# A change to a kernel

A Trainium2 kernel in raw Bass. Each change is traced through the code before it is run; then its result is given, and at the end why.

## The inputs

From the reference program:

~~~python
D_MODEL = 1024
BATCH = 1
SEQ = 512
DEPTH = 2
CHUNK = 64
EPS = 1e-6
PLE_DIM = 256
D_FF = 2816
FFN_RES = 0.5
N_EVEN = (DEPTH + 1) // 2
N_ODD = DEPTH // 2
GLA_HEADS = 4
GLA_V = D_MODEL // 2
GLA_DV = GLA_V // GLA_HEADS
GLA_QK = GLA_V // 2
GLA_DK = GLA_QK // GLA_HEADS
GLA_RANK = 16
GLA_GATE_TEMP = 16.0
LRU_WIDTH = D_MODEL // 2
LRU_BLOCKS = 8
LRU_BW = LRU_WIDTH // LRU_BLOCKS
CONV_W = 4
LRU_C = 8.0
MIX0_SPLITS = [int(c) for c in np.cumsum([GLA_QK, GLA_QK, GLA_V, GLA_V, GLA_RANK, LRU_WIDTH])]
MIX0_COLS = 2 * GLA_QK + 2 * GLA_V + GLA_RANK + 2 * LRU_WIDTH
MIX0_OUT = GLA_V + LRU_WIDTH
HG_DK = 128
HG_HEADS = D_MODEL // HG_DK
HG_DV = 128
HG_K = HG_HEADS * HG_DK
HG_V = HG_HEADS * HG_DV
MIX1_SPLITS = [HG_K, 2 * HG_K, 2 * HG_K + HG_V]
MIX1_COLS = 2 * HG_K + 2 * HG_V
MLA_HEADS = 8
QK_NOPE_DIM = 64
QK_ROPE_DIM = 32
V_HEAD_DIM = 64
Q_LORA_RANK = 256
KV_LORA_RANK = 128
QK_HEAD_DIM = QK_NOPE_DIM + QK_ROPE_DIM
D_ATTN = MLA_HEADS * V_HEAD_DIM
def setup_inputs(seed=0):
    out = dict(first_inputs(seed))
    for name, value in second_inputs(seed + 1).items():
        if name != "x":
            out[name + "_2"] = value
    return out
def setup_inputs(seed=0):
    import zlib
    import numpy as np
    out = dict(_drawn_inputs(seed))
    spreads = {}
    factors = {'ple_norm': 4.833,
     'gla_gate_bias': 3.187,
     'gla_head_norm': 2.734,
     'lru_conv_b': 2.976,
     'lru_ba': 8.0,
     'lru_bx': 8.0,
     'hgrn_lb_logits': 8.0,
     'hgrn_head_norm': 2.746,
     'norm2_w_2': 2.731,
     'b_ada_2': 3.376,
     'q_a_norm_w_2': 8.0,
     'kv_a_norm_w_2': 8.0,
     'q_nope_norm_w_2': 8.0,
     'q_pe_norm_w_2': 8.0,
     'k_nope_norm_w_2': 8.0,
     'k_pe_norm_w_2': 8.0,
     'conv_b_2': 8.0,
     'd_skip_2': 3.068,
     'ssd_norm_w_2': 4.032}
    for name, (base, spread) in spreads.items():
        noise = np.random.default_rng([zlib.crc32(name.encode()), seed]).standard_normal(out[name].shape)
        drawn = base * np.exp(spread * noise) if base else spread * noise
        out[name] = __import__('jax').numpy.asarray(drawn.astype(out[name].dtype))
    for name, factor in factors.items():
        out[name] = (out[name] * factor).astype(out[name].dtype)
    return out
~~~

## The kernel

This version passes the check below. Parts that the changes do not touch are left out, as marked.

~~~python
import numpy as np
from contextlib import ExitStack
import concourse.bass as bass
from concourse import mybir
F32 = mybir.dt.float32
F32R = mybir.dt.float32r
I32 = mybir.dt.int32
ALU = mybir.AluOpType
ACT = mybir.ActivationFunctionType
AX = mybir.AxisListType
MUL, ADD, SUB, MAX, MIN = ALU.mult, ALU.add, ALU.subtract, ALU.max, ALU.min
D, S, NF, FT, EPS = 1024, 512, 2816, 22, 1e-6
# ... lines 13 to 29 left out
    def then_inc(self, sig, key, by=1):
        sig.count(key, by)
        self.engine.prev = (sig, key)
        if self.inst is not None:
            self.inst.then_inc(sig.sem, by)
class Engine:
    def __init__(self, e):
        self.e, self.seen, self.prev, self.side = e, {}, None, []
    def wait_ge(self, sig, key):
        if self.e is None:
            return
        v = sig.value[key]
        if self.seen.get(sig.sem.name, 0) < v:
            self.seen[sig.sem.name] = v
            self.e.wait_ge(sig.sem, v)
# ... lines 45 to 49 left out
    def dma(self, dst, src):
        return self.issue(lambda e: e.dma_start(dst, src))
# ... lines 52 to 62 left out
    def f(self, out, in_, func, **kw):
        return self.issue(lambda e: e.activation(out, in_, func, **kw))
class Vector(Engine):
    def tt(self, out, a, b, op):
        return self.issue(lambda e: e.tensor_tensor(out, a, b, op))
# ... lines 68 to 73 left out
    def copy(self, out, a):
        return self.issue(lambda e: e.tensor_copy(out, a))
# ... lines 76 to 83 left out
    def set(self, out, v):
        return self.issue(lambda e: e.memset(out, v))
# ... lines 86 to 89 left out
    def mm(self, out, l, r, start=True, stop=True):
        return self.issue(lambda e: e.matmul(out, l, r, start=start, stop=stop, skip_group_check=True))
# ... lines 92 to 111 left out
DEFERRED = ("ffn", "mix0", "mix1", "ple")
# ... lines 113 to 116 left out
def build(nc, I, out):
    with ExitStack() as ctx:
# ... lines 119 to 121 left out
        def sb(name, shape, dt=F32, alias=None):
            n = 4 * int(np.prod(shape[1:]))
            o = off[0] if alias is None else alias
            if alias is None:
                off[0] += n + (-n) % 32
            return place(name, shape, dt, o), o
        x, _ = sb("x", [128, 8, S])
        hh, o_h = sb("hh", [128, 8, S], F32R)
        hl, o_l = sb("hl", [128, 8, S], F32R)
        sp, _ = sb("sp", [128, 16, S], F32, o_h)
        ar, o_a = sb("ar", [128, 2 * FT, S])
        uh, _ = sb("uh", [128, FT, S], F32R, o_a)
        ul, _ = sb("ul", [128, FT, S], F32R, o_a + FT * S * 4)
        ch, _ = sb("ch", [128, 8, S], F32R, o_a)
        cl, _ = sb("cl", [128, 8, S], F32R, o_a + 8 * S * 4)
# ... lines 137 to 139 left out
        VT, _ = sb("VT", [128, 3 * 128])
        identr, _ = sb("ident", [128, 128], F32R)
        ident = identr[:, :].bitcast(F32)
        ones, _ = sb("ones", [128, 128])
        tri, _ = sb("tri", [128, 128])
        above, _ = sb("above", [128, 128], F32R)
        Z, _ = sb("Z", [128, 64])
        turns, _ = sb("turns", [128, 2, 4, 16])
        rowv, _ = sb("rowv", [128, 144])
        R, _ = sb("R", [128, S])
        sq = [sb(f"sq{i}", [128, S])[0] for i in range(2)]
        acc, _ = sb("acc", [128, S])
        T1 = [sb(f"T1{i}", [128, S])[0] for i in range(2)]
        X3, o_3 = sb("X3", [128, S], F32R)
        T3 = [sb("T30", [128, S], F32, o_3)[0], sb("T31", [128, S])[0]]
        adab, _ = sb("ada", [128, 424])
# ... lines 156 to 161 stand in the diff
            return ar[:, i, :] if n == 1 else ar[:, i:i + n, :]
        c_act = small[:, 0:8]
# ... lines 164 to 166 left out
        dskip = small[:, 46:54]
        one = small[:, 55:56]
# ... lines 169 to 174 stand in the diff
        f2 = t8[5]
        ident0, above0 = ar[:, 39, 0:128], ar[:, 39, 128:256]
        V = ar[:, 40, 0:384].rearrange("p (v n) -> p v n", v=3)
        tok4 = "p (b n) -> p b n"
        angle = ar[:, 41, 16:80].rearrange(tok4, b=4)
# ... lines 180 to 183 left out
        vec_in, misc_in, stored = [signal(f"vec_in{i}") for i in range(3)], signal("misc_in"), signal("stored")
        used = signal("weights_used")
        formed = signal("pe_formed")
        hi_split, lo_split, ada_summed = signal("hi_split"), signal("lo_split"), signal("ada_summed")
        emptied = [Emptied(ctx.enter_context(nc.semaphore(f"emptied{i}"))) for i in range(8)]
        hi_part, squared, curved = signal("hi_part"), signal("squared"), signal("curved")
        lo_part, x_new, summed, worked = signal("lo_part"), signal("x_new"), signal("summed"), signal("worked")
        pooled = signal("pooled")
# ... lines 192 to 277 left out
        def raw_view(n):
            kt, width, _ = chunks[n]
# ... lines 280 to 302 left out
        def vec(name, tile, src=None, n=None, pieces=None):
# ... lines 304 to 334 left out
        def vectors(queue, tile):
            for i, (t, dst, src) in enumerate(vec_moves):
                if t == tile:
                    last = i == 0 or all(m[0] != tile for m in vec_moves[i + 1:]) and tile != 1
# ... lines 339 to 352 left out
            def take(self, key, hold=False, freed=None):
                while self.turn % 8 in self.held:
                    self.turn += 1
                b = self.turn % 8
                self.turn += 1
                bank_of[key] = b
                if b in self.kept:
                    self.pe.wait_ge(*self.kept[b])
                if freed is None:
                    emptied[b].expect(key)
                self.kept[b] = freed or (emptied[b], key)
                if hold:
                    self.held.add(b)
                return psum[b]
# ... lines 367 to 374 left out
        def pe_program(e):
# ... lines 376 to 385 left out
            def weights(g):
                pe.wait_ge(hi_split, g)
                pe.wait_ge(lo_split, g)
                hi, lo, _ = split_views(g)
                return hi, lo
            def operand(key, k):
                pe.wait_ge(hi_part, (*key, k))
                pe.wait_ge(lo_part, (*key, k))
# ... lines 394 to 428 left out
            def by_token(s, name, first, key, w=512):
                bs = [banks.take((s, name, "tok", first, t), True) for t in range(4)]
                for q in range(4):
# ... lines 432 to 434 left out
                    for t, b in enumerate(bs):
                        r = slice(128 * t, 128 * t + 128)
                        for j in range(2):
# ... lines 438 to 440 left out
                            pe.mm(b[:, 0:w], hl[:, k, r], hi[:, j, :], False, False)
                            done = pe.mm(b[:, 0:w], hh[:, k, r], hi[:, j, :], False, k == 7)
                    done.then_inc(used, g)
                    pe.advance()
                for t in range(4):
# ... lines 446 to 454 stand in the diff
                for k in range(4):
# ... lines 456 to 464 stand in the diff
                for q in range(4):
                    g = G_of[(s, "T", q)]
# ... lines 467 to 482 left out
                pe.mm(row[:, 0:424], one.to_broadcast([128, 128]), adab[:, 0:424]).then_inc(formed, (s, "row"))
# ... lines 484 to 486 left out
            def opened(s, names):
# ... lines 488 to 493 left out
                for k in range(8):
                    operand((s, "h0"), k)
                    for a in range(2):
# ... lines 497 to 500 left out
                        if k == 2 and a == 0:
                            pe.wait_ge(pooled, ("rtok", s))
# ... lines 503 to 507 left out
                    if k == 3:
# ... lines 509 to 511 left out
                        pe.mm(b[:, 1:2], adab[:, 128:256], one).then_inc(formed, (s, "c"))
            def enter(s):
# ... lines 514 to 516 left out
                if s[0] in DEFERRED:
                    if s[0] == "ple":
                        praw = ar[:, 24:26, :].rearrange("p a n -> p (a n)").rearrange("p (b c) -> p b c", b=4)
                        pe.wait_ge(misc_in, (s, "in"))
                        for c in range(2):
                            b = banks.take((s, "pt", c), freed=(lo_part, (s, "p", c)))
                            for j in range(4):
                                done = pe.tr(b[:, 128 * j:128 * j + 128], praw[:, j, 128 * c:128 * c + 128], ident[:, :])
                            done.then_inc(formed, (s, "pt", c))
                    begin(s, names[:2], hh, hl, (s, "h"))
                    token_means(s)
                    if s == STAGES[0]:
# ... lines 529 to 536 stand in the diff
                        if at == (0, 2):
                            token_means(s)
                        if at == (1, 1):
                            pe.wait_ge(pooled, ("rtok", s))
                            along(("al", s), rtok)
# ... lines 542 to 795 left out
            def mix2(s, nxt):
# ... lines 797 to 873 left out
                def scores(hd):
# ... lines 875 to 880 left out
                    for q, b, o in ((0, pair, 0), (2, pair, 128), (3, None, 0), (1, None, 0)):
# ... lines 882 to 886 left out
                        pe.mm(b[:, o + 128 * q:o + n], identr[:, :], above[:, :], False, True).then_inc(formed, (s, "sc", hd, q))
# ... lines 888 to 910 left out
                def states():
                    ad = A(43)
                    xt = sp[:, 0:4, :]
                    xd = [sp[:, 4 + i, :] for i in range(4)]
                    W = [d.rearrange(tok4, b=4) for d in xd]
# ... lines 916 to 922 stand in the diff
                        for k in range(4):
                            c = 32 * a + 8 * k
                            done = pe.tr(b[:, c:c + 8], src[32:40, 128 * k:128 * k + 128], ident[32:40, 32:40])
# ... lines 926 to 932 stand in the diff
                        src = A(16 + t)
                        for k in range(4):
                            done = pe.tr(b[:, 128 * k:128 * k + 128], src[:, 128 * k:128 * k + 128], ident[:, :])
# ... lines 936 to 943 left out
                    def weigh(t):
                        pe.wait_ge(hi_part, (s, "ad"))
# ... lines 946 to 959 stand in the diff
                        b = banks.take((s, "y2", t))
                        pe.wait_ge(*left_of((s, "sn", 2)))
# ... lines 962 to 1011 left out
                    frame_means(2)
                    yield 1
# ... lines 1014 to 1019 stand in the diff
                        along((s, "al", g), sm[:, 4 * g:4 * g + 4])
                ssd = states()
                fill = iter(BETWEEN)
                def between():
                    name = next(fill, None)
                    if name:
                        product(s, name, hh, hl, h)
                    else:
                        next(ssd, 0)
                product(s, ("xb", 2), hh, hl, h)
# ... lines 1030 to 1044 left out
                for j in range(4):
                    b = banks.take((s, "cat", j), freed=(lo_part, (s, "c", j)))
                    pe.wait_ge(*left_of((s, "val", 7)))
                    for q in range(4):
                        done = pe.tr(b[:, 128 * q:128 * q + 128], A(12 + q)[:, 128 * j:128 * j + 128], ident[:, :])
# ... lines 1050 to 1052 left out
            def constants():
                b = banks.take("vt12")
                pe.wait_ge(vec_in[1], "all")
                pe.wait_ge(vec_in[2], "all")
# ... lines 1057 to 1063 stand in the diff
                for l in range(2):
                    for t in range(4):
                        done = pe.mm(b[:, 4 * l + t:4 * l + t + 1], ar[32:40, 43, 128 * t:128 * t + 128], col("d_skip", l)[32:40, :])
# ... lines 1067 to 1070 left out
            pe.wait_ge(curved, "ident")
# ... lines 1072 to 1079 left out
            pe.wait_ge(pooled, "consts")
            pe.tr(b[:, 0:32], V[0:32, 0, :], ident[0:32, 0:32]).then_inc(formed, "vt0")
# ... lines 1082 to 1088 left out
        def act_program(e):
            act = Scalar(e)
            mms = [o for o in order if o[0] == "mm"]
            at = [0]
            begun = set()
            def step(g):
                while at[0] < len(mms) and at[0] <= g + 2:
                    i = at[0]
                    at[0] += 1
                    hi, _, src = split_views(i)
# ... lines 1099 to 1101 left out
                    act.f(hi, src, ACT.Copy).then_inc(hi_split, i)
# ... lines 1103 to 1116 left out
            def square(s, t):
                act.wait_ge(*((x_new, (BEFORE[s], t)) if s in BEFORE else arrived(t)))
                if t == 0:
                    if s in BEFORE:
                        act.wait_ge(formed, means_before(s))
                    act.f(acc[:, :], x[:, 0, :], ACT.Square).then_inc(squared, (s, 0))
# ... lines 1123 to 1198 left out
                    act.f(R[:, :], ps(("al", s))[:, :], ACT.Copy).then_inc(left(("al", s)), ("al", s))
# ... lines 1200 to 1205 left out
                act.f(R[:, :], ps(("al", s))[:, :], ACT.Copy).then_inc(left(("al", s)), ("al", s))
# ... lines 1207 to 1285 left out
                act.f(R[:, :], ps(("al", s))[:, :], ACT.Copy).then_inc(left(("al", s)), ("al", s))
            def root(key, n):
# ... lines 1288 to 1470 left out
            def mix2(s, nxt):
# ... lines 1472 to 1485 left out
                act.f(A(12)[:, 0:424], ps((s, "row"))[:, 0:424], ACT.Copy).then_inc(left((s, "row")), (s, "row"))
# ... lines 1487 to 1492 left out
                    act.f(ch[:, c, :], ps((s, "tt", c))[:, :], ACT.Copy, scale=scale).then_inc(hi_part, (s, "a", c))
# ... lines 1494 to 1553 left out
                def heads_turned(hd):
                    K = A(11) if hd % 2 else T1[1][:, :]
                    act.wait_ge(formed, (s, "kt", hd))
                    act.f(K[0:64, :], ps((s, "kt", hd))[0:64, :], ACT.Copy, scale=kq[0:64, :]).then_inc(left((s, "kt", hd)), (s, "kt", hd))
# ... lines 1558 to 1573 left out
                def turn(hd):
                    for k in (0, 2):
# ... lines 1576 to 1579 left out
                        act.f(PT(hd, k), ps(key)[:, 0:512 - 128 * k], ACT.Copy).then_inc(left(key), key)
                def states():
                    als = T1[0][:, 64:160]
                    al = als[:, 0:32].rearrange("p (b h) -> p b h", b=4)
# ... lines 1584 to 1589 left out
                    def turned(t):
                        act.wait_ge(formed, (s, "xt", t))
                        act.f(Bt[t - 4], ps((s, "xt", t))[:, :], ACT.Copy).then_inc(left((s, "xt", t)), (s, "xt", t))
                    def weigh(t):
                        for hd in (2 * t, 2 * t + 1):
# ... lines 1595 to 1597 left out
                            W = xd[hd % 4].rearrange(tok4, b=4)
# ... lines 1599 to 1604 left out
                        act.f(E2[t % 2], ps((s, "e", t))[:, :], ACT.Exp, scale=-1.0).then_inc(left((s, "e", t)), (s, "e", t))
                    def frames(t):
                        act.wait_ge(worked, (s, "yg", t))
# ... lines 1608 to 1614 stand in the diff
                    yield 1
                    turned(4)
                    turned(5)
# ... lines 1618 to 1637 left out
                def between():
# ... lines 1639 to 1645 left out
                    else:
                        act.wait_ge(worked, (s, "conv", 7))
# ... lines 1648 to 1666 left out
                for j in range(4):
                    act.wait_ge(formed, (s, "cat", j))
                    part((s, "c", j), ps((s, "cat", j))[:, :], ch[:, j, :])
                    act.wait_ge(*(left_of((s, "al", j // 2)) if j % 2 else (worked, (s, "yn", j))))
# ... lines 1671 to 1673 left out
            def constants():
# ... lines 1675 to 1687 left out
                yield 1
                yield 1
                act.wait_ge(worked, "onelb")
# ... lines 1691 to 1696 stand in the diff
                act.f(turns[:, 1, :, :], angle, ACT.Sin).then_inc(curved, "sin")
                act.f(turns[:, 0, :, :], angle, ACT.Sin, scale=0.5).then_inc(curved, "half")
                act.own()
                act.f(turns[:, 0, :, :], turns[:, 0, :, :], ACT.Square).then_inc(curved, "half2")
                yield 1
            act.wait_ge(pooled, "ident")
            act.f(identr[:, :], ident0, ACT.Copy).then_inc(curved, "ident")
            act.wait_ge(pooled, "v0")
            vectors(act, 0)
            act.wait_ge(pooled, "above")
            act.f(above[:, :], above0, ACT.Copy).then_inc(curved, "above")
            for t in (1, 3, 5, 7):
                act.wait_ge(formed, ("xin", t))
                act.f(x[:, t, :], ps(("xin", t))[:, :], ACT.Copy).then_inc(curved, ("xin", t))
# ... lines 1711 to 1723 left out
        def dve_program(e):
            dve = Vector(e)
            at = [0]
            begun = set()
            def shifted(g, some=None):
                s, first = shift_of[g]
                n, _, _, t0, tn = shape[g]
                w, rows, o = (256, some, 24) if s[0] == "ffn2" else (424, range(t0, t0 + tn), 0)
                src = raw_view(n)
                dve.wait_ge(raw_in[n % RAW], n)
                for t in rows:
                    k = first + t
                    shift = mod[:, 48 * s[1] + o + k:48 * s[1] + o + k + 1]
                    if k == 0:
                        dve.wait_ge(*left_of(("ada", 47)))
                        if s[0] == "ffn2":
                            dve.wait_ge(formed, (("mix2", s[1]), "row"))
                        elif s[1]:
                            dve.wait_ge(formed, (("ffn2", 0), "c"))
                        dve.ts(adab[:, 0:w], src[:, t, 0:w], shift, MUL).then_inc(worked, (s, "shift", 0))
# ... lines 1744 to 1747 left out
            def step(g):
# ... lines 1749 to 1753 left out
                while at[0] < len(order):
# ... lines 1755 to 1758 left out
                    if o[0] == "mm":
                        hi, lo, src = split_views(o[1])
                        dve.wait_ge(hi_split, o[1])
                        dve.tt(lo, src, hi.bitcast(F32), SUB).then_inc(lo_split, o[1])
                    else:
                        _, i, n = o
                        src = raw_view(n)
# ... lines 1766 to 1769 left out
                        dve.ts(adab[:, 0:256], src[:, 0, :], c_act[:, 0:1], MUL).then_inc(worked, ("ada", i, 0))
# ... lines 1771 to 1784 left out
            def by_token(s, name, first):
                for q in range(4):
# ... lines 1787 to 1793 stand in the diff
                    if t == 1:
                        dve.ts(T1[0][:, :], acc[:, :], f2[:, 0:1], MUL, s2=EPS * EPS * D / 128, op1=ADD).then_inc(summed, (s, "f2", 0))
                    dve.own()
                    dve.stt(T1[0][:, :], sq[t % 2][:, :], f2[:, t:t + 1], T1[0][:, :], MUL, ADD).then_inc(summed, (s, "f2", t))
                dve.own()
                if t == 1:
                    dve.stt(acc[:, :], acc[:, :], EPS * D / 128, sq[1][:, :], ADD, ADD).then_inc(summed, (s, 1))
                else:
                    dve.wait_ge(summed, (s, t - 1))
                    dve.tt(acc[:, :], acc[:, :], sq[t % 2][:, :], ADD).then_inc(summed, (s, t))
            def norm_tile(s, t):
                name, i = {"ffn": lambda: ("ffn_norm", 16 * s[1] + 8 * s[2]), "mix0": lambda: ("mix_norm", 0),
                           "mix1": lambda: ("mix_norm", 8), "ple": lambda: ("ple_norm", 8 * s[1])}[s[0]]()
                dve.wait_ge(hi_part, (s, "h", t))
                dve.stt(hl[:, t, :], x[:, t, :], col(name, i + t), hh[:, t, :].bitcast(F32), MUL, SUB).then_inc(lo_part, (s, "h", t))
            def gained(nxt, t):
                s = normed_by(nxt)
                dve.wait_ge(hi_part, (s, "h0", t))
                dve.stt(hl[:, t, :], x[:, t, :], G[:, t:t + 1], hh[:, t, :].bitcast(F32), MUL, SUB).then_inc(lo_part, (s, "h0", t))
# ... lines 1813 to 1824 left out
            def modulated(s, sh, r, key=None):
                bufs = [T1[0], T1[1], T3[0], T3[1]]
                at_sh = 48 * s[1] + 8 * sh
                def low(t):
                    dve.wait_ge(hi_part, (s, "h", t))
                    dve.stt(hl[:, t, :], bufs[t % 4][:, :], mod[:, at_sh + t:at_sh + t + 1], hh[:, t, :].bitcast(F32), ADD,
                            SUB).then_inc(lo_part, (s, "h", t))
                for t in range(8):
                    if t > 3:
                        dve.wait_ge(lo_part, (s, "h", t - 4))
# ... lines 1835 to 1855 left out
                dve.copy(tk, ps(("tm", s))[:, 0:4]).then_inc(left(("tm", s)), ("tm", s))
# ... lines 1857 to 1971 left out
            def ple(s, nxt):
# ... lines 1973 to 1990 left out
                for k in range(8):
# ... lines 1992 to 1995 left out
                    dve.wait_ge(*left_of(("al", s)))
                    if k > 1:
                        dve.wait_ge(curved, (s, "g", k - 2))
                    dve.tt(T3[k % 2][:, :], ps((s, "gate", k))[:, :], R[:, :], MUL).then_inc(left((s, "gate", k)), (s, "gate", k))
# ... lines 2000 to 2008 left out
                if nxt[0] == "final":
                    step(G_of[(to, "T", 0)])
                    dve.wait_ge(formed, ("tm2", nxt))
                    dve.copy(r2, ps(("tm2", nxt))[:, 0:4]).then_inc(left(("tm2", nxt)), ("tm2", nxt))
# ... lines 2013 to 2018 stand in the diff
            def rescaled(t):
                s = ("final",)
                dve.wait_ge(*left_of(("al", s)))
                dve.stt(x[:, t, :], x[:, t, :], col("final_norm", t), R[:, :], MUL, MUL).then_inc(x_new, (s, t))
            def conv(key, dst, src, w, b):
                dve.own()
                dve.ts(dst, src, w(3), MUL, s2=b, op1=ADD).then_inc(worked, (*key, 0))
# ... lines 2026 to 2029 left out
            def row_stats(key, n, done, ev):
# ... lines 2031 to 2033 left out
                dve.wait_ge(curved, ("root", key))
                dve.recip(rr[0:n, :], rr[0:n, :]).then_inc(worked, done)
            def part(key, src, hi, lo):
                dve.wait_ge(hi_part, key)
# ... lines 2038 to 2041 left out
            def scaled_out(s, name, dst):
                k = (s, *name)
                dve.wait_ge(used, G_of[k])
                dve.wait_ge(*left_of(("al", s)))
                dve.tt(dst, ps(k)[0:dst.shape[0], :], R[0:dst.shape[0], :], MUL).then_inc(left(k), k)
            def by_rows(s, name, first, dst):
                for t in range(4):
                    k = (s, name, "tok", first, t)
                    dve.wait_ge(used, G_of[(s, name, first + 3)])
                    dve.wait_ge(pooled, ("rtok", s))
                    dve.ts(dst[:, t, :], ps(k)[:, :], rtok[:, t:t + 1], MUL).then_inc(left(k), (s, name, "tok", first, t))
            def mix0(s, nxt):
                cm = A(13)
# ... lines 2055 to 2063 left out
                def decay():
# ... lines 2065 to 2074 left out
                    dve.tt(w2, c2, w2, SUB).then_inc(worked, (s, "lf"))
# ... lines 2076 to 2184 left out
            def mix1(s, nxt):
                cm = sq[1][:, :]
# ... lines 2187 to 2306 left out
            def mix2(s, nxt):
# ... lines 2308 to 2316 left out
                dt, ad, w8 = sq[1], A(43), acc
                cm = sq[0][:, :]
# ... lines 2319 to 2325 left out
                root = rtok if l else r2
# ... lines 2327 to 2345 left out
                    dve.stt(cl[:, c, :], ps((s, "tt", c))[:, :], scale, ch[:, c, :].bitcast(F32), MUL, SUB).then_inc(lo_part, (s, "a", c))
# ... lines 2347 to 2456 left out
                def states():
                    als = T1[0][:, 64:160]
                    al = als[:, 0:32].rearrange("p (b h) -> p b h", b=4)
# ... lines 2460 to 2467 left out
                    def turned(t):
# ... lines 2469 to 2471 left out
                        dve.tt(o, ps(k)[:, :].rearrange("p (b h n) -> p b h n", b=4, h=2),
                               TKt[:, 0, :, 2 * t:2 * t + 2].unsqueeze(3).to_broadcast([128, 4, 2, 64]), MUL).then_inc(left(k), k)
                    def decayed(t):
# ... lines 2475 to 2478 left out
                        dve.tt(xd4[:, :, c].rearrange(heads4, h=2), xt[:, :, c].rearrange(heads4, h=2),
                               de[:, :, 2 * t:2 * t + 2].unsqueeze(3).to_broadcast([128, 4, 2, 64]), MUL).then_inc(worked, (s, "xd", t))
                    def state(c):
                        k = (s, "sn", c)
                        if c == 0:
                            dve.wait_ge(formed, k)
                            dve.copy(PV[1], ps(k)[:, :]).then_inc(left(k), k)
# ... lines 2486 to 2488 left out
                        dve.tt(PV[c + 1].rearrange("p (h n) -> p h n", h=8), PV[c].rearrange("p (h n) -> p h n", h=8),
                               cd[:, c, :].unsqueeze(2).to_broadcast([128, 8, 64]), MUL).then_inc(worked, (s, "pv", c))
# ... lines 2491 to 2512 left out
                    dve.copy(T1[0][:, 0:64], ps((s, "dtk"))[:, 0:64]).then_inc(left((s, "dtk")), (s, "dtk"))
                    dve.wait_ge(formed, (s, "ends"))
                    dve.copy(al, ps((s, "ends"))[:, 0:32].rearrange("p (h b) -> p b h", b=4)).then_inc(left((s, "ends")), (s, "ends"))
# ... lines 2516 to 2522 stand in the diff
                    yield 1
                    turned(3)
# ... lines 2525 to 2527 left out
                    for g in range(2):
                        k = (s, "gm", g)
                        dve.wait_ge(formed, k)
                        dve.copy(Gm[g], ps(k)[:, :]).then_inc(left(k), k)
# ... lines 2532 to 2570 left out
                def between():
# ... lines 2572 to 2583 left out
                    if i == 5:
                        dve.wait_ge(curved, (s, "dln"))
                        dve.tt(dt[32:40, :], dt[32:40, :], w8[32:40, :], ADD).then_inc(worked, (s, "dt"))
                        dve.own()
                        dve.ts(w8[32:40, :], dt[32:40, :], acol[32:40, l:l + 1], MUL).then_inc(worked, (s, "adt"))
                        dve.own()
# ... lines 2590 to 2598 stand in the diff
                for hd in range(10):
                    if hd < 8:
                        scores(hd)
# ... lines 2602 to 2612 left out
                for j in range(4):
                    dve.wait_ge(formed, (s, "cat", j))
                    part((s, "c", j), ps((s, "cat", j))[:, :], ch[:, j, :], cl[:, j, :]).then_inc(lo_part, (s, "c", j))
# ... lines 2616 to 2618 left out
                    part((s, "c", 4 + j), A(16 + j), ch[:, 4 + j, :], cl[:, 4 + j, :]).then_inc(lo_part, (s, "c", 4 + j))
                begin(s, [("out", 0), ("out", 1)])
                out_product(s, nxt, lambda t: mod[:, 48 * l + 16 + t:48 * l + 17 + t], True)
            def constants():
                dve.wait_ge(formed, "vt12")
                dve.copy(VT[:, 32:384], ps("vt12")[:, 32:384]).then_inc(left("vt12"), "vt12")
# ... lines 2625 to 2627 left out
                dve.stt(t8[3][:, 0:4], cols("lru_lambda", 0, 4), 0.0, t8[2][:, 0:4], MIN, SUB).then_inc(worked, "lam3")
# ... lines 2629 to 2635 left out
                dve.tt(t8[1], l0, t8[0], SUB).then_inc(worked, "lb in0")
                dve.tt(t8[2], l1, t8[0], SUB).then_inc(worked, "lb in")
# ... lines 2638 to 2648 left out
                dve.tt(t8[5], t8[3], t8[1], SUB).then_inc(worked, "lb")
                dve.own()
                dve.ts(onelb, t8[5], -1.0, MUL, s2=1.0, op1=ADD).then_inc(worked, "onelb")
                yield 1
# ... lines 2653 to 2658 stand in the diff
                magic = 1.5 * 2.0 ** 23
                c1 = 6.28125
                c2 = 2029 / 2.0 ** 20
                c3 = float(np.float32(2 * np.pi - c1 - c2))
                top = float(np.float32(3.1415925))
                pos, nt = A(41)[:, 0:4], A(41)[:, 80:144].rearrange("p (b n) -> p b n", b=4)
                dve.wait_ge(misc_in, "rows")
                dve.copy(pos, A(41)[:, 4:8].bitcast(I32)).then_inc(worked, "a0")
# ... lines 2667 to 2672 left out
                dve.ts(nt, nt, magic, SUB).then_inc(worked, "a3")
# ... lines 2674 to 2682 left out
            for t in (0, 2, 4, 6):
                dve.wait_ge(formed, ("xin", t))
                dve.copy(x[:, t, :], ps(("xin", t))[:, :]).then_inc(x_new, (None, t))
                if t == 2:
                    dve.wait_ge(formed, "vt0")
                    dve.copy(VT[:, 0:32], ps("vt0")[:, 0:32]).then_inc(left("vt0"), "vt0")
# ... lines 2689 to 2700 left out
        def pool_program(e):
            pool = Vector(e)
            n = [0]
            def then(inst, key=None):
                n[0] += 1
                inst.then_inc(pooled, ("op", n[0]) if key is None else key)
                pool.own()
            def chunk_mask(dst, w, key):
                then(pool.set(dst, 1.0))
                then(pool.set(dst.rearrange("p (c n) -> p c n", n=w)[:, :, 0:1], 0.0), key)
            def power(dst, src, w, key):
                then(pool.tt(dst, src, mhalf[:, 0:w] if w == 4 else mhalf[:, 0:1].to_broadcast([128, w]), ALU.pow), key)
            then(pool.set(ident0, 0.0))
            then(pool.set(ar[:, 40, 0:384], 0.0), "v0")
            then(pool.select(ident0, [[-1, 128]], 0, 1, ALU.not_equal, 1.0), "ident")
            then(pool.set(ones[:, :], 1.0 / D))
            then(pool.set(tri[:, :], 1.0))
            then(pool.select(tri[:, :], [[1, 128]], 0, -1, ALU.is_ge, 0.0))
            then(pool.set(above0, 0.0))
            then(pool.select(above0, [[-1, 128]], 0, 1, ALU.is_ge, 1e30), "above")
            then(pool.set(Z[:, :], 0.0))
# ... lines 2722 to 2743 stand in the diff
                wraw = ar[:, 26:30, :].rearrange("p a n -> p (a n)")
                pool.wait_ge(used, G_of[(BEFORE[s], "w2", 0, 7)])
                pool.dma(praw, I['p'][l, 0].rearrange("(b p) c -> p b c", p=128)).then_inc(misc_in, (s, "p"), 16)
                pool.dma(wraw.rearrange("p (t n) -> p t n", t=2),
                         I['ple_proj'][l].rearrange("(t p) n -> p t n", p=128)).then_inc(misc_in, (s, "in"), 16)
# ... lines 2749 to 2755 left out
            def mix0(s, nxt):
# ... lines 2757 to 2759 left out
                for a, name in enumerate(('lru_wa', 'lru_wx')):
                    for h in range(2):
                        pool.dma(wbd[64 * h:64 * h + 64, a, :, 64 * h:64 * h + 64],
                                 I[name][0].rearrange("(t h) i j -> h i t j", h=2)[h]).then_inc(misc_in, (s, "wbd", a, h), 16)
                pool.dma(ar[0:16, 12, 0:256], I['gla_gate_up'][0]).then_inc(misc_in, (s, "in"), 16)
                chunk_mask(A(13), 64, (s, "cm"))
                roots(nxt)
            def mix1(s, nxt):
                pool.wait_ge(formed, ("tm", s))
                chunk_mask(sq[1][:, :], 64, (s, "cm"))
                for j in range(4):
                    r = sm[:, 8 * j:8 * j + 8]
                    pool.wait_ge(worked, (s, "om", j))
                    power(r, r, 8, (s, "or", j))
# ... lines 2774 to 2780 stand in the diff
                pool.wait_ge(worked, (s, "signed", 1, 2))
                pool.wait_ge(worked, "cos")
                pool.wait_ge(curved, "sin")
                for i in range(2):
                    for j in range(2):
                        w = signed[:, 64 * i + 32 * j:64 * i + 32 * j + 32].unsqueeze(1).to_broadcast([128, 4, 32])
                        t4 = tables[i][j].rearrange(tok4, b=4)
# ... lines 2788 to 2792 left out
                CW, SW = (a.rearrange(tok4, b=4) for a in tables[1])
                kn, tk2 = (A(14)[:, 128 * i:128 * i + 128].rearrange(tok4, b=4) for i in (2, 3))
# ... lines 2795 to 2797 left out
                then(pool.tt(kn, pe4, scr[:, 32:36].unsqueeze(2).to_broadcast([128, 4, 32]), MUL))
                then(pool.tt(pe4, kn, CW, MUL))
# ... lines 2800 to 2805 stand in the diff
            def ffn(s, nxt):
                if nxt and nxt[0] == "ple":
# ... lines 2808 to 2813 stand in the diff
            sp_q = Engine(e)
            def send(n):
# ... lines 2816 to 2818 left out
                for c, src in pieces:
                    if len(src.shape) == 2:
                        moves.append((v[:, :, c:c + src.shape[1]], src.rearrange("(t p) n -> p t n", p=128)))
# ... lines 2822 to 2827 left out
                for i, (d, r) in enumerate(moves):
                    sp_q.dma(d, r).then_inc(raw_in[n % RAW], n if i == len(moves) - 1 else (n, i), 16)
            for b in range(4):
                sp_q.dma(xs_in[:, b, :], xin[:, b, :]).then_inc(x_in[b], "all", 16)
# ... lines 2832 to 2834 left out
            for t in range(8):
                sp_q.wait_ge(*left_of(("res", t)))
                sp_q.dma(od[:, :, 128 * t:128 * t + 128], bufs[t][:, :].rearrange("p (b n) -> p b n", b=4)).then_inc(stored, t, 16)
            sp_q.wait_ge(stored, 7)
            sp_q.wait_ge(misc_in, (("ple", 1), "in"))
# ... lines 2840 to 2866 left out
~~~

## The check

Each version is built for the chip and then run in the instruction-level simulator with its race detector on. The run must end, and the outputs must be finite and agree with the reference within bounds. A version can fail by a data race, a semaphore race, a deadlock, NaN or inf, wrong values, a read of memory that it has not written, or a refusal by the build. The simulator fills memory that was never written with NaN and refuses most reads of bytes that still belong to an earlier tile. The race detector takes semaphore waits and drains, with what follows from them, as order. Queue order serves between TensorE's matmuls and transposes, except in the row-tile case below; on another engine it does not order a compute instruction's write after an earlier compute instruction's read, whatever the distance. It also counts as data races, when nothing orders them, two engines on one PSUM bank and 32-partition quadrant, reads included; two matmuls from different row tiles of one tiling mode into one bank and quadrant; and two Pool instructions in which different Q7 cores both read or both write the same 16 partitions, the cores being counted from each operand's start partition. A wait on an engine's compute instruction covers its earlier compute instructions. Most reads of SBUF or PSUM bytes last written under another tensor's name are refused, padding included.

## Change 1, to the kernel above

~~~diff
--- before.py
+++ after.py
@@ -156,6 +156,7 @@
         mod, _ = sb("mod", [128, 96])
         G, _ = sb("G", [128, 8])
         small, _ = sb("small", [128, 160])
+        rts, _ = sb("rts", [128, 8], F32R)
         assert off[0] <= nc.sbuf_top, (off[0], nc.sbuf_top)
         psum = [ctx.enter_context(nc.psum_tensor(f"ps{i}", [128, S], F32)) for i in range(8)]
         def A(i, n=1):
@@ -169,6 +170,7 @@
         mhalf = small[:, 56:60]
         r2 = small[:, 60:64]
         rtok = small[:, 64:68]
+        rth, rtl = rts[:, 0:4], rts[:, 4:8]
         tk = small[:, 68:72]
         t8 = [small[:, 72 + 8 * i:80 + 8 * i] for i in range(6)]
         sm = small[:, 120:160]
@@ -446,9 +448,10 @@
                     banks.drop((s, name, "tok", first, t))
             def means(key, src, last=None):
                 b = banks.take(key)
+                n = len(src) - 1
                 for k in range(4):
                     for i, a in enumerate(src):
-                        done = pe.mm(b[:, k:k + 1], a[:, 128 * k:128 * k + 128], last if i and last is not None else ones[:, 0:1], i == 0, i == 1)
+                        done = pe.mm(b[:, k:k + 1], a[:, 128 * k:128 * k + 128], last if i and last is not None else ones[:, 0:1], i == 0, i == n)
                 done.then_inc(formed, key)
             def along(key, v, hold=False):
                 b = banks.take(key, hold)
@@ -456,9 +459,20 @@
                     done = pe.mm(b[:, 128 * k:128 * k + 128], v[:, k:k + 1].to_broadcast([128, 128]), ident[:, :])
                 done.then_inc(formed, key)
             def token_means(s):
+                if s[0] in DEFERRED:
+                    pe.wait_ge(summed, (s, 7))
+                    means(("tm", s), (acc,))
+                    return
                 pe.wait_ge(summed, (s, 6))
                 pe.wait_ge(squared, (s, 7))
                 means(("tm", s), (acc, sq[1]))
+            def along_parts(s):
+                b = banks.take(("al", s))
+                pe.wait_ge(pooled, ("root parts", s))
+                for k in range(4):
+                    pe.mm(b[:, 128 * k:128 * k + 128], rtl[:, k:k + 1].to_broadcast([128, 128]), identr[:, :], True, False)
+                    done = pe.mm(b[:, 128 * k:128 * k + 128], rth[:, k:k + 1].to_broadcast([128, 128]), identr[:, :], False, True)
+                done.then_inc(formed, ("al", s))
             def entered(s):
                 bs = [banks.take((s, "T", "tok", 0, t), True) for t in range(4)]
                 row = banks.take((s, "row"), True)
@@ -529,8 +543,7 @@
                         next(con)
                     product(s, names[2], hh, hl, (s, "h"), True)
                     begun.add(G_of[(s, *names[2])])
-                    pe.wait_ge(pooled, ("rtok", s))
-                    along(("al", s), rtok)
+                    along_parts(s)
                     return
                 if s[0] == "mix2":
                     for at in entered(s):
@@ -916,7 +929,7 @@
                     Bt = [sp[:, 8, :], sp[:, 9, :]]
                     PV = [None, sp[:, 10, :], sp[:, 11, :], sp[:, 12, :]]
                     E2 = [T3[1][:, :], sp[:, 13, :]]
-                    adh, adl = hl[32:40, 6, :], hl[32:40, 7, :]
+                    adh, adl = hl[:, 6, :], hl[:, 7, :]
                     b = banks.take((s, "dtk"))
                     pe.wait_ge(worked, (s, "ad"))
                     for a, src in enumerate((sq[1], ad)):
@@ -926,7 +939,7 @@
                     done.then_inc(formed, (s, "dtk"))
                     b = banks.take((s, "ends"))
                     pe.wait_ge(worked, (s, "ends"))
-                    pe.mm(b[:, 0:32], one[32:40, :].to_broadcast([8, 128]), sq[0][32:40, 0:32]).then_inc(formed, (s, "ends"))
+                    pe.mm(b[:, 0:32], one.to_broadcast([128, 128]), sq[0][:, 0:32]).then_inc(formed, (s, "ends"))
                     def turned(t):
                         b = banks.take((s, "xt", t))
                         pe.wait_ge(curved, (s, "xb", t // 4))
@@ -946,14 +959,14 @@
                         pe.wait_ge(lo_part, (s, "ad"))
                         for hd in (2 * t, 2 * t + 1):
                             b = banks.take((s, "w", hd))
-                            row = identr[32:40, 32 + hd:33 + hd].to_broadcast([8, 128])
+                            row = identr[:, 32 + hd:33 + hd].to_broadcast([128, 128])
                             pe.mm(b[:, :], row, adl, True, False)
                             pe.mm(b[:, :], row, adh, False, False)
                             pe.mm(b[:, :].rearrange(tok4, b=4), above[:, :], identr[:, :].unsqueeze(1).to_broadcast([128, 4, 128]),
                                   False, True).then_inc(formed, (s, "w", hd))
                         b = banks.take((s, "e", t))
                         pe.wait_ge(worked, (s, "X3"))
-                        rows = X3[32:40, 128 * t:128 * t + 128]
+                        rows = X3[:, 128 * t:128 * t + 128]
                         pe.mm(b[:, :], rows, adl, True, False)
                         pe.mm(b[:, :], rows, adh, False, True).then_inc(formed, (s, "e", t))
                     def frames(t):
@@ -1014,6 +1027,7 @@
                     pe.wait_ge(squared, (s, "y", 3))
                     frame_means(3)
                     banks.drop((s, "ystat"))
+                    yield 1
                     yield 1
                     pe.wait_ge(pooled, (s, "v8"))
                     for g in range(2):
@@ -1057,7 +1071,7 @@
                 pe.tr(b[:, 0:128], V[:, 0, :], ident[:, :])
                 pe.tr(b[:, 128:256], V[:, 1, :], ident[:, :])
                 pe.tr(b[:, 256:384], V[:, 2, :], ident[:, :]).then_inc(formed, "vt12")
-                for _ in range(5):
+                for _ in range(6):
                     yield 1
                 b = banks.take("skip")
                 pe.wait_ge(worked, "skip rows")
@@ -1608,7 +1622,7 @@
                         act.f(E2[t % 2], A(16 + t), ACT.Square).then_inc(squared, (s, "y", t))
                     act.wait_ge(worked, (s, "ad"))
                     act.wait_ge(used, G_of[(s, "z", 3)])
-                    act.f(hl[32:40, 6, :], A(43)[32:40, :], ACT.Copy).then_inc(hi_part, (s, "ad"))
+                    act.f(hl[:, 6, :], A(43), ACT.Copy).then_inc(hi_part, (s, "ad"))
                     act.wait_ge(worked, (s, "de"))
                     act.f(cd, al, ACT.Exp, scale=-1.0).then_inc(curved, (s, "cd"))
                     act.f(de, de, ACT.Exp).then_inc(curved, (s, "de"))
@@ -1691,6 +1705,7 @@
                 act.f(lnlb, t8[5], ACT.Ln).then_inc(curved, "lnlb")
                 act.f(ln1lb, onelb, ACT.Ln).then_inc(curved, "ln1lb")
                 act.f(acol[32:40, :], cols("a_log", 0, 2)[32:40, :], ACT.Exp).then_inc(curved, "a_exp")
+                yield 1
                 yield 1
                 yield 1
                 act.wait_ge(worked, "angle")
@@ -1787,7 +1802,7 @@
                     step(G_of[(s, name, first + q)])
                     dve.advance()
             def add_square(s, t):
-                if t == 0 or t == 7:
+                if t == 0 or t == 7 and s[0] not in DEFERRED:
                     return
                 dve.wait_ge(squared, (s, t))
                 if s[0] == "final":
@@ -2013,6 +2028,7 @@
                     shifted(G_of[(to, "T", 3)])
                 for t in range(4, 8):
                     normed(nxt, t)
+                add_square(nxt, 7)
                 enter(nxt)
             def final(s, nxt):
                 entered(nxt, ("al2", s), lambda: token_roots(s))
@@ -2516,7 +2532,8 @@
                     dve.own()
                     dve.tt(de, TKt[:, 1], al, SUB).then_inc(worked, (s, "de"))
                     dve.wait_ge(hi_part, (s, "ad"))
-                    dve.tt(hl[32:40, 7, :], ad[32:40, :], hl[32:40, 6, :].bitcast(F32), SUB).then_inc(lo_part, (s, "ad"))
+                    dve.tt(hl[:, 7, :], ad, hl[:, 6, :].bitcast(F32), SUB).then_inc(lo_part, (s, "ad"))
+                    dve.wait_ge(pooled, (s, "X3"))
                     shares(X3, 64).then_inc(worked, (s, "X3"))
                     for c in range(3):
                         turned(c)
@@ -2590,9 +2607,9 @@
                         dve.wait_ge(pooled, (s, "cm"))
                         dve.scan(ad[32:40, :], cm[32:40, :], w8[32:40, :]).then_inc(worked, (s, "ad"))
                         dve.own()
-                        dve.tt(cm[32:40, 0:32].rearrange("p (h b) -> p h b", b=4),
-                               ad[32:40, :].rearrange(tok4, b=4)[:, :, 127].unsqueeze(1).to_broadcast([8, 8, 4]),
-                               ident[32:40, 32:40].unsqueeze(2).to_broadcast([8, 8, 4]), MUL).then_inc(worked, (s, "ends"))
+                        dve.tt(cm[:, 0:32].rearrange("p (h b) -> p h b", b=4),
+                               ad.rearrange(tok4, b=4)[:, :, 127].unsqueeze(1).to_broadcast([128, 8, 4]),
+                               ident[:, 32:40].unsqueeze(2).to_broadcast([128, 8, 4]), MUL).then_inc(worked, (s, "ends"))
                 heads_turned(0)
                 conv_from(2)
                 product(s, "xb", 3)
@@ -2653,6 +2670,7 @@
                 dve.wait_ge(curved, "a_exp")
                 dve.tt(dif, ln1lb, lnlb, SUB).then_inc(worked, "dif")
                 shares(ar[:, 43, :], 64).then_inc(worked, "skip rows")
+                yield 1
                 yield 1
                 dve.wait_ge(formed, "skip")
                 dve.copy(dskip, ps("skip")[:, 0:8]).then_inc(left("skip"), "skip")
@@ -2722,22 +2740,15 @@
             then(pool.set(Z[:, 32:33], 1 / 128))
             then(pool.set(mhalf, -0.5))
             then(pool.set(one, 1.0), "consts")
-            rows = [(16, I['inv_freq'][0:16].rearrange("(o n) -> o n", o=1))]
-            rows += [(32, I[name][l:l + 1, :]) for name in ('q_pe_norm_w_2', 'k_pe_norm_w_2') for l in range(2)]
-            at = 0
-            for w, src in rows:
-                pool.dma(rowv[:, at:at + w], src.to_broadcast([128, w])).then_inc(misc_in, ("row", at), 16)
-                at += w
-            for b in range(4):
-                pool.dma(ar[:, 41, 4 + b:5 + b].bitcast(I32),
-                         I['positions_2'][0, 128 * b:128 * b + 128].rearrange("(p o) -> p o", o=1)).then_inc(misc_in, "rows" if b == 3 else ("pos", b), 16)
             vectors(pool, 1)
             vectors(pool, 2)
-            pool.wait_ge(misc_in, "rows")
             def roots(s):
                 if s is not None:
                     pool.wait_ge(*left_of(("tm", s)))
                     power(rtok, tk, 4, ("rtok", s))
+                    if s[0] in DEFERRED:
+                        then(pool.copy(rth, rtok), ("root high", s))
+                        then(pool.tt(rtl, rtok, rth.bitcast(F32), SUB), ("root parts", s))
             def inputs(s):
                 l = s[1]
                 praw = ar[:, 24:26, :].rearrange("p a n -> p (a n)").rearrange("p (b c) -> p b c", b=4)
@@ -2774,7 +2785,8 @@
                 roots(nxt)
             def mix2(s, nxt):
                 pool.wait_ge(used, end_of(BEFORE[s]) if BEFORE[s][0] != "final" else end_of(BEFORE[BEFORE[s]]))
-                chunk_mask(sq[0][:, :], 128, (s, "cm"))
+                chunk_mask(sq[0][:, :], 128, (s, "mask"))
+                then(pool.set(A(43), 0.0), (s, "cm"))
                 scr, signed = A(38), A(3)[:, 0:128]
                 Tt = A(4, 4)
                 tables = [(scr[:, 256:384], scr[:, 384:512]), (A(14)[:, 0:128], A(14)[:, 128:256])]
@@ -2800,6 +2812,8 @@
                 for h in range(2):
                     then(pool.tt(tk2[:, :, 16 * h:16 * h + 16], kn[:, :, 16 - 16 * h:32 - 16 * h], SW[:, :, 16 * h:16 * h + 16], MUL))
                 then(pool.tt(pe4, pe4, tk2, ADD), (s, "kpe"))
+                pool.wait_ge(worked, (s, "conv", 6))
+                then(pool.set(X3[:, :].bitcast(F32), 0.0), (s, "X3"))
                 pool.wait_ge(worked, (s, "v8"))
                 power(sm[:, 0:8], sm[:, 0:8], 8, (s, "v8"))
                 roots(nxt)
@@ -2808,6 +2822,16 @@
                     inputs(nxt)
                 roots(nxt)
             roots(STAGES[0])
+            rows = [(16, I['inv_freq'][0:16].rearrange("(o n) -> o n", o=1))]
+            rows += [(32, I[name][l:l + 1, :]) for name in ('q_pe_norm_w_2', 'k_pe_norm_w_2') for l in range(2)]
+            at = 0
+            for w, src in rows:
+                pool.dma(rowv[:, at:at + w], src.to_broadcast([128, w])).then_inc(misc_in, ("row", at), 16)
+                at += w
+            for b in range(4):
+                pool.dma(ar[:, 41, 4 + b:5 + b].bitcast(I32),
+                         I['positions_2'][0, 128 * b:128 * b + 128].rearrange("(p o) -> p o", o=1)).then_inc(misc_in, "rows" if b == 3 else ("pos", b), 16)
+            pool.wait_ge(misc_in, "rows")
             for s in STAGES:
                 {"ffn": ffn, "ffn2": ffn, "mix0": mix0, "mix1": mix1, "mix2": mix2, "ple": ple, "final": final}[s[0]](s, NEXT[s])
         def sp_program(e):
~~~

### Trace

1. Hunks in order.
- New SBUF tile `rts` [128, 8] F32R, with views `rth`, `rtl`.
- PE `means`: stop flag `i == n`. For DEFERRED stages `token_means` waits `summed (s,7)` and uses `(acc,)` only. New `along_parts` waits `pooled ("root parts", s)`.
- PE `enter`: `along_parts(s)` replaces `along(("al", s), rtok)`.
- PE mix2 `states`: `adh`, `adl`, `one`, `sq[0]`, `row`, `rows` widen from partitions 32:40 to 0:128. One extra yield.
- PE `constants`: 6 yields, was 5.
- ACT: the `hl[:, 6, :]` copy widens. One extra yield in `constants`.
- DVE: `add_square` runs t = 7 for DEFERRED. `ple` calls `add_square(nxt, 7)`. The `hl[:, 7, :]` and "ends" ops widen. New wait `pooled (s,"X3")`. One extra yield.
- Pool: the `rowv` and position DMAs and the "rows" wait move behind `roots(STAGES[0])`. `roots` writes `rth`, `rtl`. mix2 sets `A(43)` and `X3` to 0.

2. Space. `rts` is 8 × 4 = 32 bytes per partition. The total cannot be formed, since the tiles of lines 137 to 139 are left out.

3. `means` with one source. n = 0, i = 0, so start and stop are both True. Column k of the bank gets `acc[:, 128k:128k+128]` against `ones[:, 0:1]`; `last` is unused at i = 0. With two sources n = 1, the old value. Is `acc` complete? At t = 7 `add_square` waits `squared (s,7)` and `summed (s,6)`, adds `sq[7 % 2]` = `sq[1]`, and increments `summed (s,7)`, the key PE waits on. The sum equals the old pair `(acc, sq[1])`. Whether every path into a DEFERRED stage calls `add_square(s, 7)` is decided in left-out lines; only `ple` shows the call. For `ple` into "final", `t == 7 and s[0] not in DEFERRED` returns at once.

4. `along_parts`. For k = 0..3: low part with start, high part without, into columns 128k:128k+128. The Trainium skill, "PSUM — Partial Sum Buffer", says a first matmul clears the written-bits of the whole bank but not the data. Group k−1 is finished before group k starts, so nothing accumulates onto a cleared sum. Both operands are F32R. `rth` and `rtl` are written through `rts`, the name PE reads. Is the rewrite ordered after the earlier PE read? `roots(s)` waits `left_of(("tm", s))`, a DVE copy of a bank that PE forms after the previous stage's `along_parts`; that chain orders it. `then` ends in `pool.own()`, which stands between power, copy and subtract; its body is left out. Readers of `rtok` still wait `("rtok", s)`.

5. Moved DMAs. Before, they were issued ahead of `vectors(pool, 1)`; now Pool first waits in `roots(STAGES[0])` for `("tm", s)`. PE's `token_means(s)` stands before `if s == STAGES[0]:` and `next(con)`, so "tm" does not need the constants on PE. DVE's `dve.wait_ge(misc_in, "rows")` moves one yield later, in step with ACT's `angle` wait and PE's "skip". A cycle needs DVE to reach that wait before its "tm" copy; the driving `next` calls are left out. Semaphore values: 5 row DMAs and 4 position DMAs give 9 × 16 = 144 at "rows", and `pool.wait_ge(misc_in, "rows")` still precedes every later `misc_in` DMA printed.

6. `A(43)`. Pool zeroes all 128 partitions and carries the key `(s,"cm")`, which DVE waits on before `dve.scan(ad[32:40, :], ...)`. ACT's widened read waits `worked (s,"ad")`, so it follows both writes. The Pool write follows `pool.wait_ge(used, end_of(...))`; a wait on PE covers PE's earlier reads of `ar[32:40, 43]`. All these accesses use the name `ar`. The mask in `sq[0]` is written one Pool op before the key, so the wait covers it.

7. Values of the widened products. "ends": `cm[p, h, b]` = `ad[p, 128b+127]` × `ident[p, 32+h]`, zero for p outside 32:40, summed over 128 partitions by `one`, a [128, 1] view set to 1.0. "w": `row` is column 32+hd of the identity and picks partition 32+hd of `adl`, `adh`. `adh` = copy of `A(43)` and `adl` = `ad − adh` are 0 outside 32:40, so no NaN enters from that side. The `hl[:, 6, :]` write follows `used` for `(s,"z",3)`, and DVE's write to `hl[:, 7, :]` follows it through `hi_part (s,"ad")`. Both DVE inputs start at partition 0. The write to `cm[:, 0:32]` follows `dve.own()`.

8. `X3`, writers by name. `X3` is F32R and `T30` is an F32 alias at `o_3`. `T3[0]` is written under "T30" in `modulated` and `ple`, so a widened read of `X3` needs a full rewrite; `pool.set(X3[:, :].bitcast(F32), 0.0)` gives one under the name `X3`. `shares(X3, 64)` follows it through `pooled (s,"X3")`, and PE through `worked (s,"X3")`. Is the memset ordered after the last use of `T3[0]`? It waits `worked (s,"conv",6)`. Buffers indexed `% 2` would make conv 6 the last user of `T3[0]`, but the conv lines are left out.

9. `X3`, dtype of the writer. The matmuls `pe.mm(b[:, :], rows, adl, ...)` read `X3[:, 128t:128t+128]` as F32R. Partitions 0:32 and 40:128 were not read before; unless `shares` covers them (left out), their only writer is a memset whose output pattern is F32. Every other printed F32R operand is written through its F32R view: `act.f(identr[:, :], ident0, ACT.Copy)`, `act.f(above[:, :], above0, ACT.Copy)`, `hh`, `hl`, `ch`, `cl`, and the new `rth`, `rtl`. The kernel spends two staging buffers, `ident0` and `above0`, and two ACT copies rather than letting Pool build those tiles in place, and `.bitcast(F32)` appears on reads only. The Trainium skill, "DMA: Bandwidth & Descriptors", treats a float32r destination as always a cast, so F32R is a distinct format that a writer produces. This memset is the one write to an F32R tensor that skips it and then feeds TensorE. Whether the build refuses an F32 producer of an F32R matmul operand, the Trainium skill does not say. If accepted, the bits are zero and the product is right.

10. Pool writing F32R. `pool.copy(rth, rtok)` and `pool.tt(rtl, ...)` have F32R outputs in SBUF, all starting at partition 0. No printed Pool instruction did this before, and on its legality the Trainium skill does not say.

11. Weighing. The orderings that can be traced close (steps 4 to 7); those of steps 3, 5 and 8 rest on left-out lines and would show as a build error, a deadlock or a race. The build comes first and is the same on every schedule. Two new operands stand out there: the F32-typed write into `X3` read as F32R by the "e" matmuls, and Pool's F32R outputs. The first breaks the pattern of every other F32R producer. The forecast is a refusal by the build, with a pass as the next most likely result.

Verdict before the run: the build refuses it (chance of passing: 36 in 100).

### Result

The version passed the check. It also gave the right result on a Trainium2 chip.

## Why change 1 passed

A near version read memory that it had not written, or went out of bounds:

~~~text
RuntimeError: Attempt to read data for sbuf tensor X3_81 (id: 38) accessed memory that's potentially conflicting with
  - T30_82 (line 121, 
~~~

From that version to this one:

~~~diff
--- before.py
+++ after.py
@@ -2814,5 +2814,5 @@
                 then(pool.tt(pe4, pe4, tk2, ADD), (s, "kpe"))
                 pool.wait_ge(worked, (s, "conv", 6))
-                then(pool.set(T3[0][:, :], 0.0), (s, "X3"))
+                then(pool.set(X3[:, :].bitcast(F32), 0.0), (s, "X3"))
                 pool.wait_ge(worked, (s, "v8"))
                 power(sm[:, 0:8], sm[:, 0:8], 8, (s, "v8"))
~~~

The exposed place is the widened operand `rows = X3[:, 128 * t:128 * t + 128]`, formerly partitions 32:40. `T30` is an alias at `o_3`; `ple` writes those bytes through `T3[0]`, and `modulated` uses them as a buffer (the lines that fill it are left out). The check refuses most reads of bytes last written under another tensor's name. `then(pool.set(X3[:, :].bitcast(F32), 0.0), (s, "X3"))` rewrites all 128 partitions under the name `X3`. DVE waits on `pooled (s, "X3")` before `shares(X3, 64)`, and PE waits on `worked (s, "X3")`.

The near version wrote the same zeros through `T3[0][:, :]`, so bytes that `shares` does not rewrite stayed under `T30`. The message names that pair, a read of `X3_81` conflicting with `T30_82`. It does not name the reader; likely the "e" matmul on partitions outside 32:40, as the body of `shares` is left out. Before change 1 the narrow slice likely read only what `shares` writes.

The deciding rule comes from the check's statement and the message. The near version's bits are also zero, so harm on a chip is unlikely (not run). The F32 view on the memset and Pool's F32R outputs `rth`, `rtl` were accepted by the build, and the chip result was right.

The trace in hindsight. Step 8 found the deciding line and judged the name under which it writes correctly; it left open only the order after the last use of `T3[0]`, which rests on left-out lines. Steps 9 to 11 overrode it. Step 9 says "This memset is the one write to an F32R tensor that skips it" and also that the Trainium skill does not say whether the build refuses this. Step 11 still forecast a refusal because the write "breaks the pattern of every other F32R producer". It assumed a builder rule against this memset from the pattern of the other F32R producers. The cast statement cited from "DMA: Bandwidth & Descriptors" concerns DMAs, not an engine memset. The printed code gives no reason for `ident0` and `above0`, which unlike this line hold values other than zero, and nothing against this line: step 9 itself noted that its bits are zero. With no rule to cite and the traceable orderings closed, the forecast should have been a pass.

Step 6 holds: ACT's widened read follows the scan through `worked (s, "ad")`, and Pool's zeroing through DVE's wait on `pooled (s, "cm")` before the scan. Step 11 counts step 5 both among the orderings that close and among those that rest on left-out lines; only the second is right. Step 5's 9 × 16 = 144 recounts.

To carry over. When a matmul operand widens to more partitions of an aliased tile, check that the added partitions were last written under the name being read, with a wait chain to the reader. A zero memset through `.bitcast(F32)` of the F32R tile did that here and built; for such a memset, a departure from the pattern of the other F32R producers is no ground for forecasting a refusal.
